# Dense expert up-projection: one-hot and coefficient tiles re-laid with the expert index innermost, per-token operands stored as pairs

A Trainium2 kernel in Tile, reviewed for correctness before it was run.

## The reference

~~~python
import math
import jax
import jax.numpy as jnp
from jax import lax
import numpy as np
D_MODEL = 1024
BATCH = 1
SEQ = 512
DEPTH = 2
HEAD_DIM = 64
HGRN_WIDTH = D_MODEL // 4
HGRN_HEADS = HGRN_WIDTH // HEAD_DIM
HGRN_KEY_DIM = HEAD_DIM
HGRN_VAL_DIM = HEAD_DIM
HGRN_KEY_WIDTH = HGRN_HEADS * HGRN_KEY_DIM
HGRN_CHUNK = 64
ATTN_WIDTH = 3 * D_MODEL // 8
ATTN_HEADS = ATTN_WIDTH // HEAD_DIM
DILATED_PAIRS = ((128, 1), (512, 4), (2048, 16))
ATTN_BLOCK = 128
NUM_BUCKETS = 32
MAX_DISTANCE = 2048
SSM_WIDTH = D_MODEL - HGRN_WIDTH - ATTN_WIDTH
SSM_HEADS = SSM_WIDTH // HEAD_DIM
SSM_GROUPS = 2
SSM_STATE = 128
SSM_CONV = 4
SSM_CHUNK = 64
SSM_CONV_CH = SSM_WIDTH + 2 * SSM_GROUPS * SSM_STATE
MIX_WIDTH = HGRN_WIDTH + ATTN_WIDTH + SSM_WIDTH
IN_SIZES = (HGRN_KEY_WIDTH, HGRN_KEY_WIDTH, HGRN_WIDTH, HGRN_WIDTH, ATTN_WIDTH, ATTN_WIDTH, ATTN_WIDTH, SSM_WIDTH, SSM_CONV_CH, SSM_HEADS)
IN_COLS = 2 * HGRN_KEY_WIDTH + 2 * HGRN_WIDTH + 3 * ATTN_WIDTH + SSM_WIDTH + SSM_CONV_CH + SSM_HEADS
PEER_HEADS = 8
PEER_NKEYS = 128
PEER_EXPERTS = PEER_NKEYS * PEER_NKEYS
PEER_DKEY = 128
PEER_HALF = PEER_DKEY // 2
PEER_TOPK = 16
PEER_TOKEN_BLOCK = 128
NORM_EPS = 1e-6
kernel_name = 'hymba_style_hgrn2_dilated_ssd_peer'
def rms_norm(x, w):
    xf = x.astype(jnp.float32)
    xf = xf * lax.rsqrt(jnp.mean(xf * xf, axis=-1, keepdims=True) + NORM_EPS)
    return (xf * w.astype(jnp.float32)).astype(x.dtype)
def t5_bucket(dist):
    max_exact = NUM_BUCKETS // 2
    d = np.maximum(dist, 1).astype(np.float32)
    large = max_exact + (np.log(d / max_exact) / np.log(MAX_DISTANCE / max_exact) * (NUM_BUCKETS - max_exact)).astype(np.int32)
    large = np.minimum(large, NUM_BUCKETS - 1)
    return np.where(dist < max_exact, dist, large).astype(np.int32)
def hgrn2_mixer(q, f, i, g, lower_bound, norm_w):
    bsz, seq, _ = q.shape
    H, K, V, C = HGRN_HEADS, HGRN_KEY_DIM, HGRN_VAL_DIM, HGRN_CHUNK
    lb = lower_bound.astype(jnp.float32)
    forget = lb + (1.0 - lb) * jax.nn.sigmoid(f.astype(jnp.float32))
    log_f = jnp.log(forget)
    key = 1.0 - forget
    qs = q.astype(jnp.float32) * (K ** -0.5)
    def chunks(t, d):
        return t.reshape(bsz, seq // C, C, H, d).swapaxes(0, 1)
    causal = jnp.asarray(np.tril(np.ones((C, C), dtype=bool)))[None, :, :, None, None]
    def step(state, inp):
        qc, kc, vc, lc = inp
        b = jnp.cumsum(lc, axis=1)
        o = jnp.einsum('bthk,bhkv->bthv', qc * jnp.exp(b), state)
        decay = jnp.exp(jnp.where(causal, b[:, :, None] - b[:, None, :], -jnp.inf))
        a = jnp.einsum('bthk,bshk,btshk->btsh', qc, kc, decay)
        o = o + jnp.einsum('btsh,bshv->bthv', a, vc)
        b_end = b[:, -1]
        state = state * jnp.exp(b_end)[..., None] + jnp.einsum('bshk,bshv->bhkv', kc * jnp.exp(b_end[:, None] - b), vc)
        return state, o
    state0 = jnp.zeros((bsz, H, K, V), jnp.float32)
    _, o = lax.scan(step, state0, (chunks(qs, K), chunks(key, K), chunks(i.astype(jnp.float32), V), chunks(log_f, K)))
    o = o.swapaxes(0, 1).reshape(bsz, seq, H, V)
    o = rms_norm(o, norm_w) * jax.nn.silu(g.astype(jnp.float32).reshape(bsz, seq, H, V))
    return o.reshape(bsz, seq, H * V)
def dilated_branch(q, k, v, rel_bias, window, dil):
    bsz, seq, H, Dh = q.shape
    blk = ATTN_BLOCK
    n_back = window // dil
    L = seq // dil
    nb = -(-L // blk)
    Lp = nb * blk
    def residue(t):
        return t.reshape(bsz, L, dil, H, Dh).transpose(0, 2, 3, 1, 4)
    qb = jnp.pad(residue(q), ((0, 0), (0, 0), (0, 0), (0, Lp - L), (0, 0))).reshape(bsz, dil, H, nb, blk, Dh)
    def key_windows(t):
        tp = jnp.pad(residue(t), ((0, 0), (0, 0), (0, 0), (blk, Lp - L), (0, 0)))
        tb = tp.reshape(bsz, dil, H, nb + 1, blk, Dh)
        return jnp.concatenate([tb[:, :, :, :-1], tb[:, :, :, 1:]], axis=4)
    kw, vw = key_windows(k), key_windows(v)
    qi = np.arange(blk)[:, None]
    kj = np.arange(2 * blk)[None, :]
    delta = qi - kj + blk
    band = (delta >= 0) & (delta <= n_back)
    key_pos = (np.arange(nb)[:, None, None] - 1) * blk + kj[None]
    mask = jnp.asarray(band[None] & (key_pos >= 0))
    bucket = t5_bucket(np.maximum(delta, 0) * dil)
    bias = rel_bias.astype(jnp.float32)[bucket].transpose(2, 0, 1)
    s = jnp.einsum('bghnid,bghnjd->bghnij', qb, kw).astype(jnp.float32) + bias[None, None, :, None]
    s = jnp.where(mask[None, None, None], s, -jnp.inf)
    lse = jax.nn.logsumexp(s, axis=-1)
    p = jnp.exp(s - lse[..., None])
    o = jnp.einsum('bghnij,bghnjd->bghnid', p, vw.astype(jnp.float32))
    o = o.reshape(bsz, dil, H, Lp, Dh)[:, :, :, :L].transpose(0, 3, 1, 2, 4).reshape(bsz, seq, H, Dh)
    lse = lse.reshape(bsz, dil, H, Lp)[..., :L].transpose(0, 3, 1, 2).reshape(bsz, seq, H)
    return o, lse
def dilated_attention_mixer(q, k, v, q_norm_w, k_norm_w, rel_bias):
    bsz, seq, _ = q.shape
    H, Dh = ATTN_HEADS, HEAD_DIM
    q = rms_norm(q.reshape(bsz, seq, H, Dh), q_norm_w) * (Dh ** -0.5)
    k = rms_norm(k.reshape(bsz, seq, H, Dh), k_norm_w)
    v = v.reshape(bsz, seq, H, Dh)
    outs, lses = [], []
    for window, dil in DILATED_PAIRS:
        o, lse = dilated_branch(q, k, v, rel_bias, window, dil)
        outs.append(o)
        lses.append(lse)
    w = jax.nn.softmax(jnp.stack(lses, axis=0), axis=0)
    o = jnp.sum(w[..., None] * jnp.stack(outs, axis=0), axis=0)
    return o.reshape(bsz, seq, H * Dh)
def mamba2_mixer(z, xbc, dt, conv_w, conv_b, dt_bias, a_log, d_skip, norm_w):
    bsz, seq, _ = z.shape
    H, P, G, N, Q = SSM_HEADS, HEAD_DIM, SSM_GROUPS, SSM_STATE, SSM_CHUNK
    R = H // G
    xbc = lax.conv_general_dilated(xbc, conv_w[:, None, :], window_strides=(1,), padding=((SSM_CONV - 1, 0),),
                                   dimension_numbers=('NWC', 'WIO', 'NWC'), feature_group_count=SSM_CONV_CH) + conv_b
    xbc = jax.nn.silu(xbc.astype(jnp.float32))
    xs, bm, cm = jnp.split(xbc, [SSM_WIDTH, SSM_WIDTH + G * N], axis=-1)
    xs = xs.reshape(bsz, seq, H, P)
    bm = bm.reshape(bsz, seq, G, N)
    cm = cm.reshape(bsz, seq, G, N)
    dt = jax.nn.softplus(dt.astype(jnp.float32) + dt_bias.astype(jnp.float32))
    A = -jnp.exp(a_log.astype(jnp.float32))
    def chunks(t):
        return t.reshape((bsz, seq // Q, Q) + t.shape[2:]).swapaxes(0, 1)
    causal = jnp.asarray(np.tril(np.ones((Q, Q), dtype=bool)))[None, :, :, None]
    def step(state, inp):
        xc, dtc, bc, cc = inp
        bh = jnp.repeat(bc, R, axis=2)
        ch = jnp.repeat(cc, R, axis=2)
        cum = jnp.cumsum(dtc * A, axis=1)
        decay = jnp.exp(jnp.where(causal, cum[:, :, None, :] - cum[:, None, :, :], -jnp.inf))
        scores = jnp.einsum('bthn,bshn->btsh', ch, bh) * decay
        y = jnp.einsum('btsh,bshp->bthp', scores, xc * dtc[..., None])
        y = y + jnp.einsum('bthn,bhpn->bthp', ch, state) * jnp.exp(cum)[..., None]
        to_end = jnp.exp(cum[:, -1:] - cum) * dtc
        state = state * jnp.exp(cum[:, -1])[:, :, None, None] + jnp.einsum('bsh,bshn,bshp->bhpn', to_end, bh, xc)
        return state, y
    state0 = jnp.zeros((bsz, H, P, N), jnp.float32)
    _, y = lax.scan(step, state0, (chunks(xs), chunks(dt), chunks(bm), chunks(cm)))
    y = y.swapaxes(0, 1).reshape(bsz, seq, H, P)
    y = y + d_skip.astype(jnp.float32)[:, None] * xs
    y = y.reshape(bsz, seq, SSM_WIDTH) * jax.nn.silu(z.astype(jnp.float32))
    y = rms_norm(y.reshape(bsz, seq, G, SSM_WIDTH // G), norm_w.reshape(G, SSM_WIDTH // G))
    return y.reshape(bsz, seq, SSM_WIDTH)
def peer_ffn(x, w_query, sub_keys, down, up):
    bsz, seq, D = x.shape
    T = bsz * seq
    H, K, TB = PEER_HEADS, PEER_TOPK, PEER_TOKEN_BLOCK
    xt = x.reshape(T, D)
    q = (xt @ w_query).reshape(T, H, 2, PEER_HALF)
    s = jnp.einsum('thcd,cnd->thcn', q, sub_keys).astype(jnp.float32)
    sv, si = lax.top_k(s, K)
    cand_s = (sv[:, :, 0, :, None] + sv[:, :, 1, None, :]).reshape(T, H, K * K)
    cand_i = (si[:, :, 0, :, None] * PEER_NKEYS + si[:, :, 1, None, :]).reshape(T, H, K * K)
    top_s, pos = lax.top_k(cand_s, K)
    idx = jnp.take_along_axis(cand_i, pos, axis=-1)
    gate = jax.nn.softmax(top_s, axis=-1)
    def expert_block(args):
        xb, ib, gb = args
        a = jnp.einsum('thkd,td->thk', down[ib], xb).astype(jnp.float32)
        c = (gb * jax.nn.gelu(a)).astype(up.dtype)
        return jnp.einsum('thk,thkd->td', c, up[ib]).astype(x.dtype)
    nblk = T // TB
    out = lax.map(expert_block, (xt.reshape(nblk, TB, D), idx.reshape(nblk, TB, H, K), gate.reshape(nblk, TB, H, K)))
    return out.reshape(bsz, seq, D)
def hybrid_layer(x, attn_norm_w, w_in, lower_bound, hgrn_norm_w, q_norm_w, k_norm_w, rel_bias,
                 ssm_conv_w, ssm_conv_b, ssm_dt_bias, ssm_a_log, ssm_d, ssm_norm_w, w_out,
                 ffn_norm_w, peer_w_query, peer_sub_keys, peer_down, peer_up):
    u = rms_norm(x, attn_norm_w) @ w_in
    points = [int(p) for p in np.cumsum(IN_SIZES)[:-1]]
    hq, hf, hi, hg, aq, ak, av, sz, sxbc, sdt = jnp.split(u, points, axis=-1)
    mix = jnp.concatenate([
        hgrn2_mixer(hq, hf, hi, hg, lower_bound, hgrn_norm_w).astype(x.dtype),
        dilated_attention_mixer(aq, ak, av, q_norm_w, k_norm_w, rel_bias).astype(x.dtype),
        mamba2_mixer(sz, sxbc, sdt, ssm_conv_w, ssm_conv_b, ssm_dt_bias, ssm_a_log, ssm_d, ssm_norm_w).astype(x.dtype),
    ], axis=-1)
    x = x + (mix @ w_out).astype(x.dtype)
    x = x + peer_ffn(rms_norm(x, ffn_norm_w), peer_w_query, peer_sub_keys, peer_down, peer_up)
    return x
def setup_inputs(seed: int = 0) -> dict:
    key = jax.random.key(seed)
    ks = jax.random.split(key, 20)
    def nrm(k, shape, scale):
        return jax.random.normal(k, shape, jnp.float32) * scale
    dt0 = jnp.exp(jax.random.uniform(ks[10], (DEPTH, SSM_HEADS), jnp.float32, math.log(1e-3), math.log(1e-1)))
    return {
        'x': nrm(ks[0], (BATCH, SEQ, D_MODEL), 1.0),
        'attn_norm_w': 1.0 + nrm(ks[1], (DEPTH, D_MODEL), 0.02),
        'w_in': nrm(ks[2], (DEPTH, D_MODEL, IN_COLS), D_MODEL ** -0.5),
        'hgrn_lower_bounds': nrm(ks[3], (DEPTH, HGRN_KEY_WIDTH), 0.5),
        'hgrn_norm_w': 1.0 + nrm(ks[4], (DEPTH, HGRN_VAL_DIM), 0.02),
        'q_norm_w': 1.0 + nrm(ks[5], (DEPTH, HEAD_DIM), 0.02),
        'k_norm_w': 1.0 + nrm(ks[6], (DEPTH, HEAD_DIM), 0.02),
        'rel_bias': nrm(ks[7], (NUM_BUCKETS, ATTN_HEADS), 0.1),
        'ssm_conv_w': nrm(ks[8], (DEPTH, SSM_CONV, SSM_CONV_CH), SSM_CONV ** -0.5),
        'ssm_conv_b': nrm(ks[9], (DEPTH, SSM_CONV_CH), 0.02),
        'ssm_dt_bias': dt0 + jnp.log(-jnp.expm1(-dt0)),
        'ssm_a_log': jnp.log(jax.random.uniform(ks[11], (DEPTH, SSM_HEADS), jnp.float32, 1.0, 16.0)),
        'ssm_d': 1.0 + nrm(ks[12], (DEPTH, SSM_HEADS), 0.02),
        'ssm_norm_w': 1.0 + nrm(ks[13], (DEPTH, SSM_WIDTH), 0.02),
        'w_out': nrm(ks[14], (DEPTH, MIX_WIDTH, D_MODEL), MIX_WIDTH ** -0.5),
        'ffn_norm_w': 1.0 + nrm(ks[15], (DEPTH, D_MODEL), 0.02),
        'peer_w_query': nrm(ks[16], (DEPTH, D_MODEL, PEER_HEADS * PEER_DKEY), D_MODEL ** -0.5),
        'peer_sub_keys': nrm(ks[17], (DEPTH, 2, PEER_NKEYS, PEER_HALF), PEER_HALF ** -0.5),
        'peer_down': nrm(ks[18], (DEPTH, PEER_EXPERTS, D_MODEL), D_MODEL ** -0.5),
        'peer_up': nrm(ks[19], (DEPTH, PEER_EXPERTS, D_MODEL), D_MODEL ** -0.5),
    }
def reference(x, attn_norm_w, w_in, hgrn_lower_bounds, hgrn_norm_w, q_norm_w, k_norm_w, rel_bias,
              ssm_conv_w, ssm_conv_b, ssm_dt_bias, ssm_a_log, ssm_d, ssm_norm_w, w_out,
              ffn_norm_w, peer_w_query, peer_sub_keys, peer_down, peer_up):
    lb = jnp.cumsum(jax.nn.softmax(hgrn_lower_bounds.astype(jnp.float32), axis=0), axis=0)
    lb = lb - lb[0]
    for l in range(DEPTH):
        x = hybrid_layer(x, attn_norm_w[l], w_in[l], lb[l], hgrn_norm_w[l], q_norm_w[l], k_norm_w[l], rel_bias,
                         ssm_conv_w[l], ssm_conv_b[l], ssm_dt_bias[l], ssm_a_log[l], ssm_d[l], ssm_norm_w[l], w_out[l],
                         ffn_norm_w[l], peer_w_query[l], peer_sub_keys[l], peer_down[l], peer_up[l])
    return x
_drawn_inputs = setup_inputs
def setup_inputs(seed=0):
    import zlib
    import numpy as np
    out = dict(_drawn_inputs(seed))
    spreads = {}
    factors = {'hgrn_norm_w': 7.522,
     'q_norm_w': 8.0,
     'k_norm_w': 8.0,
     'rel_bias': 4.962,
     'ssm_conv_b': 2.787,
     'ssm_d': 6.437,
     'ssm_norm_w': 3.728,
     'ffn_norm_w': 8.0,
     'peer_w_query': 3.103,
     'peer_sub_keys': 3.108,
     'peer_down': 3.443,
     'peer_up': 3.09}
    for name, (base, spread) in spreads.items():
        noise = np.random.default_rng([zlib.crc32(name.encode()), seed]).standard_normal(out[name].shape)
        drawn = base * np.exp(spread * noise) if base else spread * noise
        out[name] = jnp.asarray(drawn.astype(out[name].dtype))
    for name, factor in factors.items():
        out[name] = (out[name] * factor).astype(out[name].dtype)
    return out
~~~

## The kernel before

This version passed the check below.

Parts that the change does not touch are left out, as marked.

~~~python
import math
from contextlib import ExitStack
import numpy as np
import concourse.bass as bass
import concourse.tile as tile
from concourse import mybir
from concourse._compat import with_exitstack
F32 = mybir.dt.float32
F32R = mybir.dt.float32r
BF = mybir.dt.bfloat16
I32 = mybir.dt.int32
U16 = mybir.dt.uint16
U8 = mybir.dt.uint8
AF = mybir.ActivationFunctionType
OP = mybir.AluOpType
AX = mybir.AxisListType
P = 128
NG, NW = 8, 7
TB, CW, NCT = 16, 32, 4
PLAN = ([(0, 64, (0, 1)), (64, 64, (0, 1))],
        [(0, 64, (0, 1)), (64, 32, (0, 1, 2)), (96, 32, (0, 1, 2)), (0, 64, (2,))])
IT = 512
RPG = 2
FIRST = 0
AHEAD = 2
BIAS_AT = 16
ROWS = ((0, 1), (1,))
PE_ROWS = ((0, 64), (0, 0))
D = 1024
T = 512
L = 2
H2 = 256
EPS = 1e-6
NEG = -1e30
NE = 16384
STREAM = (
    [(f"x{m}", "in", 2560 + P * m, P, 8) for m in range(7)]
    + [("sz", "in", 2176, 384, 2)]
    + [(f"aq{m}", "in", 1024 + P * m, P, 8) for m in range(3)]
    + [(f"ak{m}", "in", 1408 + P * m, P, 8) for m in range(3)]
    + [("av", "in", 1792, 384, 2)]
    + [(f"hq{m}", "in", P * m, P, 8) for m in range(2)]
    + [(f"hf{m}", "in", 256 + P * m, P, 8) for m in range(2)]
    + [("hig", "in", 512, 512, 2)]
    + [(f"out{g}", "out", 512 * g, 512, 2) for g in range(2)]
    + [(f"q{m}", "q", P * m, P, 8) for m in range(8)]
)
LONE = ("hq", "hf", "hig", "x", "sz", "av", "aq0", "ak0", "aq1", "ak1", "aq2", "ak2", "out", "q")
PIECES = {}
WTOT = 0
for _n, _s, _c, _m, _k in STREAM:
    for _i in range(8 // _k):
        PIECES[_n, _i] = (_s, _c, _m, _k * _i, _k, WTOT)
        WTOT += _k * _m
NC = 54
CAND = ((0, 0, 1, 16), (16, 1, 2, 8), (32, 3, 2, 4), (40, 5, 3, 2), (46, 8, 8, 1))
LEVELS = (64, 32, 16, 8, 4, 2, 1)
NEAR = (16, 8, 4, 2, 1, 0)
C_AW, C_CW, C_CB, C_QW, C_KW, C_LB, C_DTB, C_AL, C_WD, C_FW, NS = 0, 8, 36, 43, 44, 45, 49, 50, 51, 99, 107
R_D, R_HN, R_SN, R_FN, NR = 0, 6, 70, 454, 1478
SPLIT = {(1, 3): 64}
def spread(i, n):
    return (i + 1) * n // P > i * n // P
def host_consts():
    s, t = np.arange(P)[:, None], np.arange(P)[None, :]
    within = np.zeros((P, len(NEAR), 32), np.float32)
    a, b = s % 32, np.arange(32)[None, :]
    for n, m in enumerate(NEAR):
        within[:, n] = (a // (2 * m) == b // (2 * m)) & (a % (2 * m) < m) & (b % (2 * m) >= m) if m else a == b
    sums = np.zeros((P, len(LEVELS) + 2, P), np.float32)
    for n, m in enumerate(LEVELS):
        mid = t // (2 * m) * 2 * m + m - 1
# ... lines 73 to 85 left out
    return within, sums, onehot, np.ascontiguousarray(np.broadcast_to(lnn, (6, 640)))
def bc(ap, axis, n):
    shape = list(ap.shape)
    shape.insert(axis, n)
    return ap.unsqueeze(axis).to_broadcast(shape)
@with_exitstack
def hybrid_kernel(ctx: ExitStack, tc: tile.TileContext, x, w, small, rows, keys_t, rel_bias,
# ... lines 93 to 95 left out
    V, S, PE = meter.wrap(nc.vector, "dve"), meter.wrap(nc.scalar, "act"), meter.wrap(nc.tensor, "pe")
    G = nc.gpsimd
    nc.scalar.preload_act_table_set("natural_log_exp_and_others")
    const = ctx.enter_context(tc.tile_pool(name="const", bufs=1))
    pp = ctx.enter_context(tc.tile_pool(name="pp", bufs=4))
    gp = ctx.enter_context(tc.tile_pool(name="gp", bufs=NG))
    wp = ctx.enter_context(tc.tile_pool(name="wp", bufs=NW))
    ps = ctx.enter_context(tc.tile_pool(name="ps", bufs=8, space=bass.MemoryType.PSUM))
    dr = ctx.enter_context(tc.tile_pool(name="dr", bufs=1, space=bass.MemoryType.DRAM))
    cnt = [0]
    scope = [None]
    def bank(shape, dt=F32):
        cnt[0] += 1
        return ps.tile(shape, dt, name=f"ps{cnt[0]}", tag="ps")
    BUFS = {"s4": 3, "s2": 4, "s15": 4, "T8": 1, "b8": 1, "cv": 1}
    def scr(shape, tag, dt=F32, bufs=None, pool=None):
        cnt[0] += 1
        return (pool or scope[0]).tile(shape, dt, name=f"{tag}_{cnt[0]}", tag=tag, bufs=bufs or BUFS.get(tag))
    def keep(shape, tag, dt=F32, bufs=4):
        return scr(shape, tag, dt, bufs=bufs, pool=pp)
    xd = dr.tile([T, D], F32, name="xd")
    def x_rows(l, b):
        return (x if l == 0 else xd)[b * P:(b + 1) * P, :]
    sm = [const.tile([P, NS], F32, name=f"sm{l}") for l in range(L)]
# ... lines 120 to 125 left out
    for j in range(2):
        x_first.append(gp.tile([P, D], F32, name=f"x{j}", tag="g"))
# ... lines 128 to 130 left out
    ip = const.tile([P, P], F32, name="ip")
    G.iota(ip, pattern=[[1, P]], base=0, channel_multiplier=-1, allow_small_or_imprecise_dtypes=True)
    ident = const.tile([P, P], F32, name="ident")
    V.tensor_scalar(ident, ip, 0.0, None, op0=OP.is_equal)
    negm = const.tile([P, P], F32, name="negm")
    V.tensor_scalar(negm, ip, 0.0, NEG, op0=OP.is_lt, op1=OP.mult)
    i16 = const.tile([P, 16, 16], BF, name="i16")
    G.iota(i16, pattern=[[1, 16], [0, 16]], base=0, channel_multiplier=0, allow_small_or_imprecise_dtypes=True)
    sixteen = const.tile([P, P], U16, name="sixteen")
    V.memset(sixteen, 16)
# ... lines 141 to 144 left out
    reset = resets(const.tile([P, H2], F32, name="reset"))
    bd = const.tile([P, P], F32, name="bd")
# ... lines 147 to 149 left out
    eps = const.tile([P, 1], F32, name="eps")
    V.memset(eps, EPS)
    one = const.tile([P, 1], F32, name="one")
    V.memset(one, 1.0)
    three_halves = const.tile([P, 1], F32, name="three_halves")
    V.memset(three_halves, 1.5)
    near = const.tile([P, len(NEAR), 32], U8, name="near")
    with tc.tile_pool(name="init", bufs=1) as ip_:
        nf = ip_.tile([P, len(NEAR), 32], F32, name="nf")
        nc.sync.dma_start(nf, within)
        V.tensor_copy(near, nf)
    picks = const.tile([P, len(LEVELS) + 2, P], F32, name="picks")
    nc.sync.dma_start(picks, sums)
    kt = [const.tile([P, P], F32, name=f"keys{l}") for l in range(L)]
    for l in range(L):
        nc.sync.dma_start(kt[l], keys_t[l])
    dv = dr.tile([6, P, 640], F32, name="dv")
    def make_bias():
# ... lines 168 to 171 left out
        rb = const.tile([32, 6], F32, name="rb")
        nc.sync.dma_start(rb, rel_bias)
        vec = scr([6, 640], "s4")
        for a, n in ((0, 512), (512, 128)):
            p = bank([6, n])
            PE.matmul(p, rb, oh[:, a:a + n], start=True, stop=True)
            V.tensor_tensor(vec[:, a:a + n], p, ln[:, a:a + n], OP.add)
            yield
        nc.sync.dma_start(dv, bc(vec, 1, P))
    st = {}
    lead = [[] for _ in range(L)]
    layer_pool = [None]
    def layer_state(l):
        d = st[l] = {}
        lp = layer_pool[0] = tc.tile_pool(name=f"layer{l}", bufs=1)
        lt = lp.__enter__()
        d["kT"] = lt.tile([P, 3, T], F32, name=f"kT{l}", tag="kT")
        d["v"] = lt.tile([P, 4, 384], F32, name=f"v{l}", tag="v")
        d["hS"] = lt.tile([P, 2, P], F32, name=f"hS{l}", tag="hS")
        V.memset(d["hS"], 0.0)
        d["sS"] = lt.tile([P, 2, 192], F32, name=f"sS{l}", tag="sS")
        V.memset(d["sS"], 0.0)
        d["hist"] = lt.tile([P, 7, 3], F32, name=f"hist{l}", tag="hist")
        V.memset(d["hist"], 0.0)
        s = sm[l]
        pr = d["pr"] = lt.tile([P, 12], F32, name=f"pr{l}", tag="pr")
        a = s[:, C_LB:C_LB + 4].rearrange("p (d m) -> p d m", d=2)
        V.tensor_tensor(pr[:, 6:8], a[:, 0], a[:, 1], OP.max)
        e = pr[:, 8:12].rearrange("p (d m) -> p d m", d=2)
        V.tensor_tensor(e, a, bc(pr[:, 6:8], 1, 2), OP.subtract)
        S.activation(e, e, AF.Exp)
        V.tensor_tensor(pr[:, 6:8], e[:, 0], e[:, 1], OP.add)
        V.reciprocal(pr[:, 6:8], pr[:, 6:8])
        V.tensor_tensor(e, e, bc(pr[:, 6:8], 1, 2), OP.mult)
        if l == 0:
            V.tensor_tensor(pr[:, 0:2], e[:, 0], e[:, 0], OP.subtract)
        else:
            V.tensor_tensor(pr[:, 0:2], e[:, 0], e[:, 1], OP.add)
            V.tensor_tensor(pr[:, 0:2], pr[:, 0:2], e[:, 0], OP.subtract)
        V.tensor_scalar(pr[:, 2:4], pr[:, 0:2], -1.0, 1.0, op0=OP.mult, op1=OP.add)
        V.tensor_scalar(pr[:, 4:5], s[:, C_QW:C_QW + 1], 0.125, None, op0=OP.mult)
        S.activation(pr[:, 5:6], s[:, C_AL:C_AL + 1], AF.Exp)
        V.tensor_scalar(pr[:, 5:6], pr[:, 5:6], -1.0, None, op0=OP.mult)
    def rstd(o, ss, n):
        S.activation(o, ss, AF.Ln, scale=1.0 / n, bias=eps[0:ss.shape[0]])
        S.activation(o, o, AF.Exp, scale=-0.5)
    def sigmoid(o, i):
        S.activation(o, i, AF.Exp, scale=-1.0)
        S.activation(o, o, AF.Ln, bias=one[0:o.shape[0]])
        S.activation(o, o, AF.Exp, scale=-1.0)
    def row_scale(src, y, after=None):
# ... lines 223 to 252 left out
    def halves(t, hi, lo, sub):
        S.activation(hi, t, AF.Copy)
        sub.tensor_tensor(lo, t, hi, OP.subtract)
        return hi, lo
    def product(o, lhs, rhs, first, last):
        if len(lhs) == 1:
            PE.matmul(o, lhs[0], rhs[0], start=first, stop=last)
            return
# ... lines 261 to 263 left out
    def to_T(src, dst, j, w=None):
        js = slice(j * P, (j + 1) * P)
        for g in range(2):
# ... lines 267 to 270 left out
            if w is not None:
                if len(dst) == 1:
                    for k in range(4):
                        S.activation(d[:, k, :], p[:, k, :], AF.Copy, scale=w[:, 4 * g + k:4 * g + k + 1])
                else:
                    t = scr([P, 4, P], "s2")
                    V.tensor_tensor(t, p, bc(w[:, 4 * g:4 * g + 4], 2, P), OP.mult)
                    p = t
            if len(dst) > 1:
                halves(p, d, dst[1 + g][:, :, js], V)
            elif w is None:
# ... lines 282 to 286 left out
    def gslot(shape, dt=F32):
        return gp.tile(shape, dt, name=name_("g"), tag="g")
    def half(l, h):
        lone = (l, h) == (0, 0)
        def parts(t, shape):
            return halves(t, gslot(shape, F32R), gslot(shape, F32R), V) if lone else (t,)
        def operand(src, w=None):
            o = [scr([P, 8, H2], "T8", F32R if lone else F32)]
# ... lines 295 to 306 left out
        def prefetch(n):
            while nxt[0] < min(n, len(pieces)):
# ... lines 309 to 311 left out
                t = wp.tile([P, k, m], F32, name=f"w{l}{h}{key[0]}{key[1]}", tag="w")
                nc.sync.dma_start(t, w[l][:, at:at + k * m].rearrange("p (k m) -> p k m", k=k))
                wt[key] = t
        def weight(name, i=0):
            n = pieces.index((name, i))
            prefetch(n + NW)
            for key in pieces[n:n + (AHEAD if lone else 0) + 1]:
                if key not in split and key in wt:
                    t = wt.pop(key)
                    split[key] = parts(t, list(t.shape))
            return split.pop((name, i))
        prefetch(4)
# ... lines 324 to 408 left out
        def qk_block(p, n_m, wcol, dst):
            for m in range(n_m):
                sq = scr([P, H2], "s1")
                S.activation(sq, p[:, m, :], AF.Square)
                q = bank([P, H2])
                PE.matmul(q, bd, sq, start=True, stop=True)
                rs = scr([P, H2], "s1")
                rstd(rs, q, 64)
# ... lines 417 to 445 left out
        def ssm():
            for j in range(2):
# ... lines 448 to 463 left out
                if lone:
# ... lines 465 to 469 left out
                    for g in range(2):
                        PE.matmul(sc[:, g, :], cv[:, 3 + g, tk], cv[:, 5 + g, tk], start=True, stop=True)
                    yield
                    de = scr([P, 6, P], "de", bufs=1)
# ... lines 474 to 513 left out
                else:
# ... lines 515 to 543 left out
                    for g in range(2):
                        V.tensor_tensor(de[:, 3 * g:3 * g + 3, :], de[:, 3 * g:3 * g + 3, :], bc(sc[:, g, :], 1, 3), OP.mult)
                    yield
                    y1 = bank([P, 6, 64])
                    up_ = bank([P, 2, 192])
                    for g in range(2):
                        PE.matmul(y1[:, 3 * g:3 * g + 3, :], cv[:, 5 + g, tk], d["sS"][:, g, :], start=True, stop=True)
                        PE.matmul(up_[:, g, :], Bt[:, g, :], xe[:, 3 * g:3 * g + 3, :], start=True, stop=True)
                    yield
                    ys_ = scaled(y1, dc[:, 4])
                    xs = scaled(xs, r[:, R_D:R_D + 6])
                    y0 = bank([P, 6, 64])
                    PE.matmul(y0, ident, xs, start=True, stop=False, skip_group_check=True)
                    for a in range(6):
                        PE.matmul(y0[:, a, :], de[:, a, :], xd[:, a, :], start=False, stop=False, skip_group_check=True)
                    PE.matmul(y0, ident, ys_, start=False, stop=True, skip_group_check=True)
                    sv = d["sS"].rearrange("p g (a b) -> p (g a) b", b=64)
                    for a in range(6):
                        S.activation(sv[:, a, :], sv[:, a, :], AF.Copy, scale=dc[:, 3, a:a + 1])
                    V.tensor_tensor(sv, sv, up_.rearrange("p g (a b) -> p (g a) b", b=64), OP.add)
                    while len(zs) <= j:
                        yield
                    y = scr([P, 6, 64], "s15")
# ... lines 567 to 588 left out
        def projs_h():
# ... lines 590 to 606 left out
            for p in ps_:
# ... lines 608 to 612 left out
                V.tensor_tensor(gf, gf, p[:, H2:512], OP.mult)
                V.tensor_tensor(g_, g_, bc(r[:, R_HN:R_HN + 64], 1, 4), OP.mult)
                iv.append(i_)
                gw.append(g_)
                yield
        def decays(n):
            if lone:
                bv = flat(hb).rearrange("p (c t) -> p c t", t=P)
                if n > len(LEVELS):
                    return bv
                X = scr([P, 512], "s2")
                if n == len(LEVELS):
                    X = X.rearrange("p (c t) -> p c t", t=P)
                    V.tensor_tensor(X, bv[:, :, P - 1:P].to_broadcast([P, 4, P]), bv, OP.subtract)
                    return X
                m = LEVELS[n]
                bv, Xv = (a.rearrange("p (n w m) -> p n w m", w=2, m=m) for a in (flat(hb), X))
                mid = bv[:, :, 0, m - 1:m].to_broadcast([P, 256 // m, m])
                V.tensor_tensor(Xv[:, :, 1, :], bv[:, :, 1, :], mid, OP.subtract)
                V.tensor_tensor(Xv[:, :, 0, :], mid, bv[:, :, 0, :], OP.subtract)
                return X.rearrange("p (c t) -> p c t", t=P)
            p = bank([P, 4, P])
            for j in range(4):
                PE.matmul(p[:, j, :], flat(hb)[:, j * P:(j + 1) * P], picks[:, n, :], start=True, stop=True)
            return p
        def hgrn():
# ... lines 639 to 642 left out
            for n, m in enumerate(LEVELS + (0,)):
                if m:
                    p = decays(n)
                    yield
                    X = p.rearrange("p c t -> p (c t)") if lone else scr([P, 512], "s2")
# ... lines 648 to 657 left out
                for e in range(2):
                    es = slice(e * 64, e * 64 + 64)
                    p = bank([P, 4, w])
                    for j in range(4):
                        for a, b in at_:
                            PE.matmul(p[a:a + w, j, :], lhs[es, j * P + a:j * P + a + w], rhs[es, j * P + b:j * P + b + w],
                                      start=True, stop=True)
                    if m >= 32:
                        for a, b in at_:
                            S.activation(at[a:a + w, e, :, b:b + w], p[a:a + w], AF.Copy)
                    else:
                        V.copy_predicated(diag[:, e], bc(near[:, NEAR.index(m), :], 1, 4), p)
                yield
            for a in range(0, P, 32):
                S.activation(at[a:a + 32, :, :, a:a + 32].rearrange("p e j t -> p (e j) t"),
                             diag[a:a + 32].rearrange("p e j t -> p (e j) t"), AF.Copy)
            p = decays(len(LEVELS) + 1)
            eb = scr(W2, "s2")
            S.activation(flat(eb), p.rearrange("p c t -> p (c t)"), AF.Exp)
            ee = scr([P, 4], "ee")
            S.activation(ee, p[:, :, P - 1], AF.Exp)
            V.tensor_tensor(qb, hq, eb, OP.mult)
            p = decays(len(LEVELS))
            kd = scr(W2, "s2")
            S.activation(flat(kd), p.rearrange("p c t -> p (c t)"), AF.Exp)
# ... lines 683 to 690 left out
            for c in range(2):
                po = bank([P, 4, 64])
                for m in range(2):
                    PE.matmul(po[:, 2 * m:2 * m + 2, :], qb[:, m, c * P:(c + 1) * P], d["hS"][:, m, :],
                              start=True, stop=False, skip_group_check=True)
                    for e in range(2):
                        PE.matmul(po[:, 2 * m + e, :], at[:, e, 2 * m + c, :],
                                  iv[c][:, (2 * m + e) * 64:(2 * m + e + 1) * 64], start=False, stop=True,
                                  skip_group_check=True)
                pu = bank([P, 2, P])
                for m in range(2):
                    PE.matmul(pu[:, m, :], kr[:, 2 * m + c, :], iv[c][:, m * P:(m + 1) * P], start=True, stop=True)
                yield
                for m in range(2):
# ... lines 705 to 713 left out
                yield
                V.tensor_tensor(sq, po, bc(ss[:, 4:8], 2, 64), OP.mult)
                V.tensor_tensor(mix[c][:, 0:256].rearrange("p (a b) -> p a b", b=64), sq, gw[c], OP.mult)
                yield
# ... lines 718 to 727 left out
        def head(j, a):
# ... lines 729 to 732 left out
            p = bank([P, nk])
            PE.matmul(p, qT[es, m, j * P:(j + 1) * P], d["kT"][es, m, 0:nk], start=True, stop=True)
            yield
            sc = scr([P, 512], "s2")
# ... lines 737 to 750 left out
        def attn_end(j):
            _, oa, rs = att[j]
            V.reciprocal(rs[:, 12:18], rs[:, 6:12])
            V.tensor_tensor(mix[j][:, 256:640].rearrange("p (a b) -> p a b", b=64), oa, bc(rs[:, 12:18], 2, 64), OP.mult)
            yield
        def attn():
# ... lines 757 to 823 left out
        for m in range(0, 8, 2):
            if m == 4:
                yield f"p{l}{h}"
            if m % 4 == 0:
                qp.append(wp.tile([P, 4, H2], F32, name=f"qp{l}{h}{m}", tag="w"))
            yield from proj_T("q", m, 2, qin, lambda p, m=m: S.activation(qp[-1][:, m % 4:m % 4 + 2, :], p, AF.Copy))
    def choose(l, h):
        e = st[l, h]
        qp = e.pop("qp")
        scr = lambda shape, tag, dt=F32, bufs=2: keep(shape, "k" + tag, dt, bufs)
        for j, g in ((0, 0), (0, 1), (1, 0), (1, 1)):
            if h and (j, g) == (1, 0):
# ... lines 836 to 845 left out
            for a in range(4):
                for c in range(2):
                    cs = slice(c * 64, c * 64 + 64)
                    PE.matmul(pc[c][:, a, :], qp[g][cs, a, tk], kt[l][cs, :], start=True, stop=True)
            yield
            for c in range(2):
                sb = scr([P, 4, P], "s2")
                S.activation(sb, pc[c], AF.Copy, scale=e["y"][j])
                for a in range(4):
                    o, oi, i = sv[:, c, a, :], si[:, c, a, :], sb[:, a, :]
                    r = V.max(o[:, 0:8], i)
                    if j and h:
                        behind(r.ins, lead[l][-1])
                    elif not h and (j or g):
                        behind(r.ins, e["last"])
                    V.max_index(oi[:, 0:8], o[:, 0:8], i)
                    V.match_replace(i, o[:, 0:8], i, -3e38)
                    V.max(o[:, 8:16], i)
                    V.max_index(oi[:, 8:16], o[:, 8:16], i)
                    yield
            cl = scr([P, 4, NC], "s2")
            for o, i0, ni, nj in CAND:
                ov = cl[:, :, o:o + ni * nj].rearrange("p h (a b) -> p h a b", b=nj)
                V.tensor_tensor(ov, bc(sv[:, 0, :, i0:i0 + ni], 3, nj), bc(sv[:, 1, :, 0:nj], 2, ni), OP.add)
            ts_ = scr([P, 4, 16], "ts")
            tp = scr([P, 4, 16], "tp", U16)
# ... lines 872 to 889 left out
            yield
            V.tensor_scalar(pf, pf, 45.0, 0.0, op0=OP.subtract, op1=OP.max)
            V.tensor_tensor(r[:, 0], r[:, 0], pf, OP.add)
            V.tensor_copy(pi[:, 0], r[:, 1])
            V.tensor_tensor(pi[:, 1], sixteen[:, 0:64], pi[:, 0], OP.logical_shift_right)
            V.tensor_scalar(pi[:, 1], pi[:, 1], 1, None, op0=OP.subtract)
            V.tensor_tensor(pi[:, 1], tpf, pi[:, 1], OP.bitwise_and)
            rb_ = scr([P, 2, 4, 16], "rb_", BF)
            V.tensor_copy(rb_[:, 0].rearrange("p a b -> p (a b)"), r[:, 0])
            V.tensor_copy(rb_[:, 1].rearrange("p a b -> p (a b)"), pi[:, 1])
            yield
            ij = scr([P, 2, 64], "rk")
            for c in range(2):
                eq = scr([P, 4, 16, 16], "eq", BF, 1)
                sf = scr([P, 4, 16, 16], "sf", BF)
                S.activation(sf, bc(si[:, c], 3, 16), AF.Copy)
                V.tensor_tensor(eq, bc(rb_[:, c], 2, 16), bc(i16, 1, 4), OP.is_equal)
                V.tensor_tensor(eq, eq, sf, OP.mult)
                yield
# ... lines 909 to 917 left out
            gt = e["gate"][j][:, 4 * g:4 * g + 4, :]
            V.tensor_tensor(gt, ts_, ts_[:, :, 0:1].to_broadcast([P, 4, 16]), OP.subtract)
            S.activation(gt, gt, AF.Exp)
            ss = scr([P, 8], "ss")
            V.tensor_reduce(ss[:, 0:4], gt, AX.X, OP.add)
            V.reciprocal(ss[:, 4:8], ss[:, 0:4])
            V.tensor_tensor(gt, gt, bc(ss[:, 4:8], 2, 16), OP.mult)
            yield f"t{l}{h}{j}{g}"
    def behind(ins, lead):
        tc.add_manual_dep(ins, lead.name,
                          mybir.DependencyInfo(mybir.DependencyClass.NoSync, mybir.DependencyReason.DATA),
                          reason="the leading work first")
    def gather(table, idx, i):
        t = gslot([P, D])
        nc.gpsimd.indirect_dma_start(out=t, out_offset=None, in_=table,
                                     in_offset=bass.IndirectOffsetOnAxis(ap=idx[:, i:i + 1], axis=0))
        return t
    def experts_down(l, h, j):
        d = st[l, h]
        a = scr([P, P], "a", pool=pp, bufs=1)
        for i in range(P):
# ... lines 939 to 942 left out
            g = i // RPG
            if (h, j) == (1, 0) and g < len(lead[l]):
                behind(r.ins, lead[l][g])
            yield
        u = scr([P, P], "u", pool=pp, bufs=1)
        c = keep([P, P], "c")
        V.tensor_tensor(u, a, a, OP.mult)
        V.tensor_scalar(u, u, 0.044715, 1.0, op0=OP.mult, op1=OP.add)
        V.tensor_tensor(u, u, a, OP.mult)
        V.tensor_scalar(u, u, -2.0 * math.sqrt(2.0 / math.pi), 80.0, op0=OP.mult, op1=OP.min)
        S.activation(u, u, AF.Exp)
        V.tensor_tensor(a, a, d["gate"][j].rearrange("p a b -> p (a b)"), OP.mult)
        V.tensor_scalar(u, u, 1.0, None, op0=OP.add)
        V.reciprocal(u, u)
        V.tensor_tensor(c, a, u, OP.mult)
        d.setdefault("c", []).append(c)
        yield
    def out_rows(l, b):
        return (out if l == L - 1 else xd)[b * P:(b + 1) * P, :]
    def experts_up_rows(l, j, n_pe):
        d = st[l, 1]
        xv = keep([P, D], "xv", bufs=1)
        nc.sync.dma_start(xv, xd[(2 + j) * P:(3 + j) * P, :])
        on_pe = [i for i in range(P) if spread(i, n_pe)]
        acc = [bank([P, 512]) for _ in range(2)] if on_pe else []
        for i in range(P):
            t = gather(up, d["idx"][j], i)
            if i in on_pe:
                dg = keep([P, P], "dg", bufs=2)
                S.activation(dg, ident, AF.Copy, scale=d["c"][j][:, i:i + 1])
                for n in range(2):
                    PE.matmul(acc[n], dg, t[:, n * 512:(n + 1) * 512], start=(i == on_pe[0]), stop=(i == on_pe[-1]))
            else:
                V.scalar_tensor_tensor(xv, t, d["c"][j][:, i:i + 1], xv, op0=OP.mult, op1=OP.add)
            yield
        for n, p in enumerate(acc):
            o = xv[:, n * 512:(n + 1) * 512]
            V.tensor_tensor(o, o, p, OP.add)
        nc.sync.dma_start(out_rows(l, 2 + j), xv)
        yield
    def experts_up_dense(l):
        plan = PLAN[l]
        uses = {}
        for n, (_, _, blocks) in enumerate(plan):
            for b in blocks:
                uses.setdefault(b, []).append(n)
        ijt, cp, acc = {}, {}, {}
        def prepare(b):
            d = st[l, b // 2]
            ijt[b] = scr([P, 2, P], "ijt", BF, bufs=len(uses))
            cp[b] = scr([P, 3, P], "cp", BF, bufs=len(uses))
            cr = keep([P, 2, P], "krk", bufs=2)
            ijf = keep([P, 2, P], "krk", bufs=2)
            ii = ijf.bitcast(I32)
            V.tensor_scalar(ii[:, 0], d["idx"][b % 2], 7, 127, op0=OP.logical_shift_right, op1=OP.bitwise_and)
            V.tensor_scalar(ii[:, 1], d["idx"][b % 2], 127, None, op0=OP.bitwise_and)
            V.tensor_copy(ijf, ii)
            p = bank([P, 3, P])
            PE.transpose(p[:, 0, :], ijf[:, 0], ident)
            PE.transpose(p[:, 1, :], ijf[:, 1], ident)
            PE.transpose(p[:, 2, :], d["c"][b % 2], ident)
            S.activation(ijt[b], p[:, 0:2, :], AF.Copy)
            S.activation(cr[:, 0], p[:, 2, :], AF.Copy)
            c = cp[b]
            V.tensor_copy(c[:, 0], cr[:, 0])
            V.tensor_tensor(cr[:, 1], cr[:, 0], c[:, 0], OP.subtract)
            V.tensor_copy(c[:, 1], cr[:, 1])
            V.tensor_tensor(c[:, 2], cr[:, 1], c[:, 1], OP.subtract)
        upv = up.rearrange("(l i j) d -> l i j d", l=L, j=P)
        order = [(n, i) for n, (_, ni, _) in enumerate(plan) for i in range(ni)]
        uts = {}
        def fetch(k):
            if k < len(order) and k not in uts:
                n, i = order[k]
                t = wp.tile([P, D], F32, name=f"u{l}{k}", tag="w")
                nc.sync.dma_start(t, upv[l, plan[n][0] + i])
                uts[k] = t
        cts, live = {}, [0]
        def build(n):
            i0, ni, blocks = plan[n]
            if n == 0:
                yield f"?t{l}100"
            for b in blocks:
                if uses[b][0] == n:
                    yield f"?d{l}{b // 2}{b % 2}"
                    prepare(b)
                    yield
                while live[0] + ni // CW > NCT:
                    yield
                live[0] += ni // CW
                ct = cts[n, b] = [scr([P, CW, P], "ct", bufs=NCT) for _ in range(ni // CW)]
                tb = 512 // ni
                def hot_i(t0):
                    oi = scr([P, IT], "oi", BF).rearrange("p (i t) -> p i t", t=tb)
                    V.tensor_tensor(oi, bc(ijt[b][:, 0, t0:t0 + tb], 1, ni), iota_j[:, i0:i0 + ni, 0:tb], OP.is_equal)
                    return oi
                oi = hot_i(0)
                for t0 in range(0, P, TB):
                    oj = scr([P, P, TB], "oj", BF)
                    r = V.tensor_tensor(oj, bc(ijt[b][:, 1, t0:t0 + TB], 1, P), iota_j, OP.is_equal)
                    if (n, b, t0) == (0, 0, 0):
                        behind(r.ins, st[l, 1]["first"])
                    for t1 in range(t0, t0 + TB, tb):
                        on = hot_i(t1 + tb) if t1 + tb < P else None
                        co = scr([P, 3, IT], "co", BF).rearrange("p m (i t) -> p m i t", t=tb)
                        r = V.tensor_tensor(co, bc(oi, 1, 3), bc(cp[b][:, :, t1:t1 + tb], 2, ni), OP.mult)
                        if n == 0:
                            lead[l].append(r.ins)
                        oi = on
                        yield
                        p = bank([P, tb, ni])
                        for t in range(tb):
                            for m in range(3):
                                PE.matmul(p[:, t, :], oj[:, :, t1 - t0 + t], co[:, m, :, t], start=(m == 0), stop=(m == 2))
                        for e in range(ni // CW):
                            S.activation(ct[e][:, :, t1:t1 + tb],
                                         p[:, :, e * CW:(e + 1) * CW].rearrange("p t i -> p i t"), AF.Copy)
                        yield
        def use(n):
            i0, ni, blocks = plan[n]
            for b in blocks:
                if b not in acc:
                    acc[b] = [bank([P, 512]) for _ in range(2)]
            k0 = order.index((n, 0))
            for i in range(ni):
                for m in range(NW):
                    fetch(k0 + i + m)
                ut = uts[k0 + i]
                two = spread(i // 2, SPLIT.get((l, n), 0))
                if i % 2 == 0:
                    cs = {}
                    for b in blocks:
                        c = cts[n, b][i // CW][:, i % CW:i % CW + 2, :]
                        cs[b] = halves(c, *(scr([P, 2, P], g, F32R, bufs=len(blocks) + 1) for g in ("ch", "cl")), V) if two else (c,)
                us = halves(ut, *(gslot([P, D], F32R) for _ in range(2)), V) if two else (ut,)
                for b in blocks:
                    first, last = uses[b][0] == n and i == 0, uses[b][-1] == n and i == ni - 1
                    for e in range(2):
                        product(acc[b][e], [a[:, i % 2, :] for a in cs[b]], [a[:, e * 512:(e + 1) * 512] for a in us],
                                first, last)
                if i % CW == CW - 1:
                    live[0] -= len(blocks)
                yield
            for b in blocks:
                if uses[b][-1] == n:
                    xv = wp.tile([P, D], F32, name=f"ux{l}{b}", tag="w")
                    nc.sync.dma_start(xv, xd[b * P:(b + 1) * P, :])
                    for e in range(2):
                        o = xv[:, e * 512:(e + 1) * 512]
                        V.tensor_tensor(o, o, acc[b][e], OP.add)
                    nc.sync.dma_start(out_rows(l, b), xv)
            yield
        for n in range(NW - 1):
            fetch(n)
        yield from build(0)
        yield f"b{l}"
        for n in range(len(plan)):
            yield from merge(use(n), build(n + 1) if n + 1 < len(plan) else iter(()))
    iota_j = const.tile([P, P, 16], BF, name="iota_j")
    nc.gpsimd.iota(iota_j, pattern=[[1, P], [0, 16]], base=0, channel_multiplier=0, allow_small_or_imprecise_dtypes=True)
    def scoped(name, f, *a):
        if name[0] == "m" and name[2] == "0":
            layer_state(int(name[1]))
        with tc.tile_pool(name=name, bufs=2) as pool:
            scope[0] = pool
            yield from f(*a)
        if name[0] == "m" and name[2] == "1":
            layer_pool[0].__exit__(None, None, None)
    def first():
        def later():
            for _ in range(BIAS_AT):
                yield
            yield from make_bias()
        yield from merge(half(0, 0), later())
    fg = [("m00", lambda: scoped("m00", first), []),
          ("m01", lambda: scoped("m01", half, 0, 1), ["t0001"]),
          ("u00", lambda: scoped("u00", experts_up_dense, 0), ["d001"]),
          ("m10", lambda: scoped("m10", half, 1, 0), []),
          ("m11", lambda: scoped("m11", half, 1, 1), ["u011"]),
          ("u10", lambda: scoped("u10", experts_up_dense, 1), ["d101"])]
    bg, tk = [], []
    for l in range(L):
        for h in range(2):
            tk.append((f"k{l}{h}", lambda l=l, h=h: choose(l, h), [f"p{l}{h}"]))
            for j in range(2):
                bg.append((f"d{l}{h}{j}", lambda l=l, h=h, j=j: experts_down(l, h, j), [f"t{l}{h}{j}0"]))
        for j in ROWS[l]:
            bg.append((f"u{l}1{j}", lambda l=l, j=j: experts_up_rows(l, j, PE_ROWS[l][j]), []))
    done = set()
    queues = [fg, bg, tk]
    NQ = 3
    pos, gen, vt = [0] * NQ, [None] * NQ, [0.0] * NQ
    blocked, wait = [False] * NQ, [None] * NQ
    while any(pos[k] < len(queues[k]) for k in range(NQ)):
        ready = []
        for k in range(NQ):
            if pos[k] == len(queues[k]):
                continue
            if gen[k] is None:
                name, f, deps = queues[k][pos[k]]
                if any(x not in done for x in deps):
                    blocked[k] = True
                    continue
                gen[k] = f()
            if wait[k] and wait[k] not in done:
                blocked[k] = True
                continue
            if blocked[k]:
# ... lines 1151 to 1171 left out
        if k == 1:
            f = fg[pos[0]][0] if pos[0] < len(fg) else ""
            c = PACE.get((f, name[:3]), GSTEP)
        vt[k] += c
DEBUG = False
PACE = {("u00", "d01"): 2400.0, ("u10", "d11"): 3100.0}
GSTEP = 1700.0
class Meter:
# ... lines 1180 to 1185 left out
    def wrap(self, engine, kind):
        meter = self
        class Wrapped:
            def __getattr__(self, name):
                f = getattr(engine, name)
                def call(*a, **k):
                    r = f(*a, **k)
                    o = a[0]
                    n = 1
                    for x in o.shape[1:]:
                        n *= x
                    if kind == "pe":
# ... lines 1198 to 1205 left out
                    else:
                        c = n / 0.96 + 80
                        if len(a) > 2 and name in ("max", "max_index", "match_replace", "tensor_reduce"):
                            c = 250.0
                    meter.t[kind] = meter.t.get(kind, 0.0) + c
# ... lines 1211 to 1221 left out
def layout(i):
    f = lambda a: np.ascontiguousarray(a)
    src = {"in": i["w_in"], "out": i["w_out"], "q": i["peer_w_query"]}
    src = {n: a.reshape(L, 8, P, a.shape[-1]).transpose(0, 2, 1, 3) for n, a in src.items()}
    w = np.empty((L, P, WTOT), np.float32)
    for n, c, m, k0, k, at in PIECES.values():
# ... lines 1228 to 1230 left out
    for l in range(L):
# ... lines 1232 to 1235 left out
        small[l, :, C_QW] = np.tile(i["q_norm_w"][l], 2)
        small[l, :, C_KW] = np.tile(i["k_norm_w"][l], 2)
# ... lines 1238 to 1251 left out
def kernel(**inputs):
# ... lines 1253 to 1257 left out
    for name, a in layout(inputs).items():
        arrays[f"in_{name}_dram"] = a
        args.append(nc.dram_tensor(f"in_{name}_dram", a.shape, mybir.dt.from_np(a.dtype), kind="ExternalInput").ap())
    args.append(nc.dram_tensor("out_0_dram", (T, D), F32, kind="ExternalOutput").ap())
    with _tile.TileContext(nc, schedule_with_timeline_sim=True) as tc:
        hybrid_kernel(tc, *args)
    r = _run(nc, [arrays], core_ids=[0])
    return r.results[0]["out_0_dram"].reshape(1, T, D)
~~~

## The change

The dense up pass builds, for every token, a one-hot over j and a coefficient-weighted one-hot over i, and multiplies them on the tensor engine. The change makes the expert index the innermost dimension of `oi`, `oj` and `co`, so the matmul operands become contiguous. Each per-token value in `ijt` and `cp` is stored twice, so every bf16 operand of the one-hot compares and of the coefficient multiply ends in a unit-step pair, not in a zero-step broadcast. `cp` is cut into chunks of `TC` tokens, so that its split and token dimensions fold together inside one instruction, and `iota_j` shrinks to one row of 128 values.

~~~diff
--- before.py
+++ after.py
@@ -18,9 +18,9 @@
 NG, NW = 8, 7
 TB, CW, NCT = 16, 32, 4
 PLAN = ([(0, 64, (0, 1)), (64, 64, (0, 1))],
         [(0, 64, (0, 1)), (64, 32, (0, 1, 2)), (96, 32, (0, 1, 2)), (0, 64, (2,))])
-IT = 512
+IT, TC = 512, 8
 RPG = 2
 FIRST = 0
 AHEAD = 2
 BIAS_AT = 16
@@ -988,10 +988,10 @@
                 uses.setdefault(b, []).append(n)
         ijt, cp, acc = {}, {}, {}
         def prepare(b):
             d = st[l, b // 2]
-            ijt[b] = scr([P, 2, P], "ijt", BF, bufs=len(uses))
-            cp[b] = scr([P, 3, P], "cp", BF, bufs=len(uses))
+            ijt[b] = scr([P, 2, P, 2], "ijt", BF, bufs=len(uses))
+            cp[b] = scr([P, P // TC, 3, TC, 2], "cp", BF, bufs=len(uses))
             cr = keep([P, 2, P], "krk", bufs=2)
             ijf = keep([P, 2, P], "krk", bufs=2)
             ii = ijf.bitcast(I32)
             V.tensor_scalar(ii[:, 0], d["idx"][b % 2], 7, 127, op0=OP.logical_shift_right, op1=OP.bitwise_and)
@@ -1000,15 +1000,17 @@
             p = bank([P, 3, P])
             PE.transpose(p[:, 0, :], ijf[:, 0], ident)
             PE.transpose(p[:, 1, :], ijf[:, 1], ident)
             PE.transpose(p[:, 2, :], d["c"][b % 2], ident)
-            S.activation(ijt[b], p[:, 0:2, :], AF.Copy)
+            for n in range(2):
+                S.activation(ijt[b][:, n], bc(p[:, n, :], 2, 2), AF.Copy)
             S.activation(cr[:, 0], p[:, 2, :], AF.Copy)
-            c = cp[b]
-            V.tensor_copy(c[:, 0], cr[:, 0])
-            V.tensor_tensor(cr[:, 1], cr[:, 0], c[:, 0], OP.subtract)
-            V.tensor_copy(c[:, 1], cr[:, 1])
-            V.tensor_tensor(c[:, 2], cr[:, 1], c[:, 1], OP.subtract)
+            c = [cp[b][:, :, m] for m in range(3)]
+            cv_ = [cr[:, n].rearrange("p (c t) -> p c t", t=TC) for n in range(2)]
+            V.tensor_copy(c[0], bc(cv_[0], 3, 2))
+            V.tensor_tensor(cv_[1], cv_[0], c[0][:, :, :, 0], OP.subtract)
+            V.tensor_copy(c[1], bc(cv_[1], 3, 2))
+            V.tensor_tensor(c[2], bc(cv_[1], 3, 2), c[1], OP.subtract)
         upv = up.rearrange("(l i j) d -> l i j d", l=L, j=P)
         order = [(n, i) for n, (_, ni, _) in enumerate(plan) for i in range(ni)]
         uts = {}
         def fetch(k):
@@ -1030,31 +1032,42 @@
                 while live[0] + ni // CW > NCT:
                     yield
                 live[0] += ni // CW
                 ct = cts[n, b] = [scr([P, CW, P], "ct", bufs=NCT) for _ in range(ni // CW)]
-                tb = 512 // ni
+                nc_ = 512 // ni // TC
+                tb = TC * nc_
+                def twice(t):
+                    return t.rearrange("p t (i e) -> p t i e", e=2)
+                def hot(o, which, t0, w0):
+                    n, w = o.shape[1], o.shape[2]
+                    r = V.tensor_tensor(twice(o), bc(ijt[b][:, which, t0:t0 + n, :], 2, w // 2),
+                                    bc(iota_j[:, w0:w0 + w].rearrange("p (i e) -> p i e", e=2), 1, n), OP.is_equal)
+                    return r
                 def hot_i(t0):
-                    oi = scr([P, IT], "oi", BF).rearrange("p (i t) -> p i t", t=tb)
-                    V.tensor_tensor(oi, bc(ijt[b][:, 0, t0:t0 + tb], 1, ni), iota_j[:, i0:i0 + ni, 0:tb], OP.is_equal)
+                    oi = scr([P, IT], "oi", BF).rearrange("p (t i) -> p t i", i=ni)
+                    hot(oi, 0, t0, i0)
                     return oi
                 oi = hot_i(0)
                 for t0 in range(0, P, TB):
-                    oj = scr([P, P, TB], "oj", BF)
-                    r = V.tensor_tensor(oj, bc(ijt[b][:, 1, t0:t0 + TB], 1, P), iota_j, OP.is_equal)
+                    oj = scr([P, TB, P], "oj", BF)
+                    r = hot(oj, 1, t0, 0)
                     if (n, b, t0) == (0, 0, 0):
                         behind(r.ins, st[l, 1]["first"])
                     for t1 in range(t0, t0 + TB, tb):
                         on = hot_i(t1 + tb) if t1 + tb < P else None
-                        co = scr([P, 3, IT], "co", BF).rearrange("p m (i t) -> p m i t", t=tb)
-                        r = V.tensor_tensor(co, bc(oi, 1, 3), bc(cp[b][:, :, t1:t1 + tb], 2, ni), OP.mult)
+                        co = scr([P, 3 * IT], "co", BF).rearrange("p (c m t i) -> p c m t i", m=3, t=TC, i=ni)
+                        for c in range(nc_):
+                            o = oi[:, c * TC:(c + 1) * TC, :]
+                            r = V.tensor_tensor(co[:, c].rearrange("p m t (i e) -> p m t i e", e=2), bc(twice(o), 1, 3),
+                                                bc(cp[b][:, t1 // TC + c], 3, ni // 2), OP.mult)
                         if n == 0:
                             lead[l].append(r.ins)
                         oi = on
                         yield
                         p = bank([P, tb, ni])
                         for t in range(tb):
                             for m in range(3):
-                                PE.matmul(p[:, t, :], oj[:, :, t1 - t0 + t], co[:, m, :, t], start=(m == 0), stop=(m == 2))
+                                PE.matmul(p[:, t, :], oj[:, t1 - t0 + t, :], co[:, t // TC, m, t % TC, :], start=(m == 0), stop=(m == 2))
                         for e in range(ni // CW):
                             S.activation(ct[e][:, :, t1:t1 + tb],
                                          p[:, :, e * CW:(e + 1) * CW].rearrange("p t i -> p i t"), AF.Copy)
                         yield
@@ -1097,10 +1110,10 @@
         yield from build(0)
         yield f"b{l}"
         for n in range(len(plan)):
             yield from merge(use(n), build(n + 1) if n + 1 < len(plan) else iter(()))
-    iota_j = const.tile([P, P, 16], BF, name="iota_j")
-    nc.gpsimd.iota(iota_j, pattern=[[1, P], [0, 16]], base=0, channel_multiplier=0, allow_small_or_imprecise_dtypes=True)
+    iota_j = const.tile([P, P], BF, name="iota_j")
+    nc.gpsimd.iota(iota_j, pattern=[[1, P]], base=0, channel_multiplier=0, allow_small_or_imprecise_dtypes=True)
     def scoped(name, f, *a):
         if name[0] == "m" and name[2] == "0":
             layer_state(int(name[1]))
         with tc.tile_pool(name=name, bufs=2) as pool:
~~~

## The check

The check is the build for the chip, then a run in the instruction-level simulator with its race detector on. The run must end, and the outputs must be finite and agree with the reference within bounds. The ways it can end:

A. it passes
B. a data race: two accesses to the same memory (SBUF, PSUM or DRAM) that nothing orders, a PSUM bank conflict among them
C. a semaphore race: a wait that different increments can meet, or an increment or clear that is not ordered with a wait and can change what the wait sees
D. deadlock or hang: instructions wait on each other for ever, whether the build finds the cycle, the simulator stops, or the run times out
E. NaN or inf turns up in an output or on the way
F. wrong values: finite, but they differ from the reference by more than the check allows
G. a read of memory that was never written or still holds another tile's data, or an access out of bounds
H. the build refuses the kernel: no space, an operand or instruction that the hardware rules do not allow, or a check of the builder such as low-precision accumulation
I. the chip stops the program with an error

## The review, before the run

**Shapes and trips.** For `ni=64`, `nc_ = 512//64//8 = 1` and `tb = 8`, so each `t0` has two `t1` trips. For `ni=32`, `nc_ = 2`, `tb = 16`, and there is one trip. `co` holds 1536 elements, viewed as 1×3×8×64 or 2×3×8×32, and both factor exactly. The chunk index `t1 // TC + c` is exact because `t1` is a multiple of 8, and it peaks at 15 of 16. The matmul reads `co[:, t // TC, m, t % TC, :]`, which matches the write order. `oj[:, t1 - t0 + t, :]` is the old `oj[:, :, t1 - t0 + t]`.

**Initialisation.** The two activations `S.activation(ijt[b][:, n], bc(p[:, n, :], 2, 2), AF.Copy)` cover all of `ijt`. The writes to `c[0]`, `c[1]`, `c[2]` cover all 16×3×8×2 elements of `cp`. `iota_j` is written whole, and its slice `w0:w0+w` ends at most at 128.

**Numerics.** Indices 0..127 are exact in bf16. The three-way split is the same arithmetic as before: `c[0][:, :, :, 0]` reads one copy of the rounded head, the residual goes into `cr[:, 1]`, and the last part is the residual minus `c[1]`. Products, matmul order and accumulation flags are unchanged, so the result should match the old version.

**Space.** `ijt` grows from 512 to 1024 bytes per partition and `cp` from 768 to 1536. With three blocks in layer 1 that is 3×1280 = 3840 bytes more. `iota_j` falls from 4096 to 256 bytes, which is 3840 bytes less. Layer 1 breaks even and layer 0 gains room. `oi`, `oj` and `co` keep their sizes and slot counts.

**Ordering and slots.** Tile orders ACT and DVE writes before DVE and PE reads. `oi` needs the current and the next tile, which fits the pool's two slots. `co` may now be written by two instructions before its matmuls, and the matmuls depend on both. No new PSUM bank is taken. `p` in `prepare` is read by three activations on one engine.

**PSUM accumulation.** Each column range finishes its three matmuls before the next `start`, so clearing the bank's written bits harms no open group.

**Manual edges.** `lead[l]` is filled only at `n == 0`, where `ni=64` and `nc_=1`. It still has 2×8×2 = 32 entries, and `r` is the only multiply of its trip. `hot` returns the instruction that `behind` needs. The meter sees slightly more work in `prepare`, which can nudge emission order, but no wait condition changed.

**Names.** `n` is local in `prepare` and in `hot`. `c` and `o` in `build` shadow nothing that is used later. `hot` closes over `b` but is called only within that block's own loop body.

**Least trusted place.** The `co` multiply has four free dimensions, `[3, 8, ni/2, 2]`. The Trainium skill (DVE scalar operands and state) names a form `s3s3d3_tt` with three 3-D patterns, taken here to be tensor_tensor's, so an operand that cannot fold may be refused.
- The output is contiguous and folds to one dimension.
- `bc(twice(o), 1, 3)` has steps 0, ni, 2, 1 and folds to `[3, 8·ni]`.
- The `cp` operand has steps 16, 2, 0, 1. Since 16 = 8·2, its first two dimensions fold, leaving `[24, ni/2, 2]`.

Every operand fits in three, provided the builder folds each operand separately. The chunked `cp` layout exists to make this possible. No shown line of the earlier version uses four unfolded free dimensions, so that step rests on the builder.

The one-hot compares have only three free dimensions, as the passing `eq` compare in `choose` does.

Chances: A 0.80, B 0.01, C 0.01, D 0.04, E 0.01, F 0.03, G 0.01, H 0.08, I 0.01.
Forecast: A

## The result

The version passed the check. It also gave the right result on a Trainium2 chip.

## Which parts matter

Each of these was run through the same check:

- the change without its part at lines 992 to 993 (from `ijt[b] = scr([P, 2, P], "ijt", BF, bufs=len(uses))`) of the kernel before: was refused by the build ("AssertionError: activation free size mismatch: AP[0] has 128 elements per partition, AP[1] has 256 elements per partition /   line 1110, in experts_up_dense: yield from build(0) /   line 1030, in build: prepare(b)")
- the change without its part at lines 1056 to 1102 (from `PE.matmul(p[:, t, :], oj[:, :, t1 - t0 + t], co[:, m, :, t], start=(m `) of the kernel before: was refused by the build ("ValueError: Input dims and shape must have the same length. input_dims = [["p"], ["i", "e"]], input_shape = [128, 64, 16] /   line 1110, in experts_up_dense: yield from build(0) /   line 1049, in build: oi = hot_i(0)")

## Why

The change keeps the arithmetic and alters only how operands are laid out. It holds because every producer, view and consumer of the new layouts was changed together, and the strides of the new four-dimensional multiply let each operand fold to at most three dimensions.

**Producers against tiles.** `ijt[b]` is now `[P, 2, P, 2]`, and `S.activation(ijt[b][:, n], bc(p[:, n, :], 2, 2), AF.Copy)` writes 128 × 2 elements for each `n`. The run with the old tile shapes left in stopped here: "AP[0] has 128 elements per partition, AP[1] has 256 elements per partition". `cp[b]` is filled by `c[0]`, `c[1]` and `c[2]`, each covering 16 × 8 × 2 elements. Writing only one copy of a pair would have left bytes of the tile unwritten (not run).

**The iota.** `hot` views `iota_j[:, w0:w0 + w]` as `"p (i e) -> p i e"`, so `iota_j` must be `[P, P]`. The run that left out the region from the matmul to the iota failed in `hot_i(0)` with input_shape `[128, 64, 16]`, which is the old tile sliced to 64 rows. It stopped before any matmul of the block was reached, so it says nothing about the matmul's indices.

**The coefficient multiply.** This was the riskiest instruction. Its shape is `[3, 8, ni/2, 2]`, while the Trainium skill's page on DVE scalar operands and state names a form `s3s3d3_tt` with three 3-D patterns, which the review took to be this instruction's.
- The output is contiguous and folds to one dimension.
- `bc(twice(o), 1, 3)` has steps 0, ni, 2, 1 and folds to two.
- The `cp` slice has steps 16, 2, 0, 1. Because 16 = 8·2, it folds to `[24, ni/2, 2]`.

A layout of `[P, 3, P, 2]` would have had steps 256, 2, 0, 1, and nothing in it folds. That is what the split into chunks of `TC` avoids (the unchunked layout was not run).

**Write and read of `co`.** The multiply writes chunk `c`, split `m`, token `t`, index `i`. The matmul reads `co[:, t // TC, m, t % TC, :]`. For `ni=64` the chunk is always 0. For `ni=32`, tokens 8 to 15 come from chunk 1, written by the second pass of `for c in range(nc_)`. Reading chunk 0 for every token would have given tokens 8 to 15 the values of tokens 0 to 7 where `ni` is 32 (not run).

**Ordering.** Tile derives it from the accesses, so the matmuls wait for the one or two multiplies that write the `co` they read. `oi` has two live tiles in a pool of two. `p` is one bank as before: `tb * ni` is 512, and each token's three matmuls close before the next token's start.

**Manual edges.** `lead[l]` grows only at `n == 0`, where `nc_` is 1. It gets 2 blocks × 8 × 2 = 32 entries, as before.

**Numbers.** Indices up to 127 are exact in bf16, and the three-part split performs the same subtractions as before: the first once, reading one copy of the head, and the second on both copies.

**Not settled.** No run shows whether the builder folded each operand or would also accept four unfolded dimensions. No timing is shown, so any gain in speed is open.

## On a chip

The result states that this version also gave the right result on a Trainium2 chip, so correctness there is shown for that run and not only argued. The check counts a PSUM bank conflict among the data races it looks for; the Trainium skill's PSUM page says the hardware does not arbitrate such collisions and that colliding reads mostly get wrong data. The change takes no new bank, and how its speed moved on a chip is shown nowhere.

## The review in hindsight

The forecast of A was right. The step that decided it was working out the strides of the `cp` operand: "Since 16 = 8·2, its first two dimensions fold, leaving `[24, ni/2, 2]`". The review also made the fold conditional, "provided the builder folds each operand separately", and gave H, at 0.08, the largest share of the remaining 0.20. The build went through, which agrees with the fold without proving how it was done.

The two runs with parts left out support its checks of the `ijt` shape and the `iota_j` slice, since each failed exactly where an old shape met a new view.

One small gap is real. The dimension count was done for the multiply and the compares, but not for the vector instructions in `prepare`. These have at most three free dimensions, for example 16 × 8 × 2 in `V.tensor_tensor(c[2], bc(cv_[1], 3, 2), c[1], OP.subtract)`, so nothing was hidden there.

## What to carry to other kernels

When a layout change adds a dimension to an elementwise operand, write out the steps of each operand and check which neighbours fold, because the instruction form has a fixed number of pattern dimensions. Choose the storage order so that an outer step equals the inner count times the inner step. Then change the tile, its writers, its views and the constants compared with it together. Here a tile or an iota left in its old shape was refused by the build at the first instruction or view that used it.
